# A change to a kernel

A Trainium2 kernel in raw Bass. Each change is traced through the code before it is run; then its result is given, and at the end why.

## The inputs

From the reference program:

~~~python
D_MODEL = 1024
BATCH = 1
SEQ = 1024
DEPTH = 1
DEC_BATCH = 8
DEC_SEQ = 4
PAST_LEN = 1024
PAGE_SIZE = 128
MLA_HEADS = 8
MLA_NOPE = 64
MLA_ROPE = 32
MLA_V = 64
MLA_Q_LORA = 256
MLA_KV_LORA = 128
MLA_SCALE = (MLA_NOPE + MLA_ROPE) ** -0.5
Q_BLOCK = 128
RET_HEADS = 4
RET_DK = 128
RET_DV = 128
RET_CHUNK = 128
N_EXPERTS = 64
N_GROUPS = 8
TOPK_GROUPS = 4
TOP_K = 6
EXPERT_FF = 256
SHARED_FF = 256
ROUTED_SCALE = 2.5
MOE_BLOCK = 128
ROPE_BASE = 10000.0
LN_EPS = 1e-5
RMS_EPS = 1e-6
DEEPNORM_ALPHA = (2 * DEPTH) ** 0.25
DEEPNORM_BETA = (8 * DEPTH) ** -0.25
IN_SPLITS = (MLA_Q_LORA, MLA_KV_LORA, MLA_ROPE, RET_HEADS * RET_DK, RET_HEADS * RET_DK,
             RET_HEADS * RET_DV, RET_HEADS * RET_DV, D_MODEL, D_MODEL)
IN_WIDTH = sum(IN_SPLITS)
kernel_name = 'hybrid_mla_retention_moe_deepnorm_step'
~~~

The reference program's inputs, by name, type and shape:

~~~text
x_prompt: float32 [1, 1024, 1024]
x_sample: float32 [8, 4, 1024]
cache_ckv: float32 [80, 128, 128]
cache_krope: float32 [80, 128, 32]
state_ret: float32 [8, 4, 128, 128]
page_table: int32 [8, 8]
w_in: float32 [1024, 4512]
q_norm_g: float32 [256]
w_q_up: float32 [256, 768]
kv_norm_g: float32 [128]
w_uk: float32 [128, 512]
w_uv: float32 [128, 512]
ret_gn_g: float32 [512]
w_mla_o: float32 [512, 1024]
w_ret_o: float32 [512, 1024]
w_out: float32 [1024, 1024]
ln1_g: float32 [1024]
ln1_b: float32 [1024]
w_router: float32 [1024, 64]
router_bias: float32 [64]
w_exp_gate: float32 [64, 1024, 256]
w_exp_up: float32 [64, 1024, 256]
w_exp_down: float32 [64, 256, 1024]
w_sh_gate: float32 [1024, 256]
w_sh_up: float32 [1024, 256]
w_sh_down: float32 [256, 1024]
ln2_g: float32 [1024]
ln2_b: float32 [1024]
~~~

## The kernel

This version passes the check below. Parts that the changes do not touch are left out, as marked.

~~~python
from contextlib import ExitStack
import concourse.bass as bass
from concourse import mybir
ALU = mybir.AluOpType
ACT = mybir.ActivationFunctionType
F32 = mybir.dt.float32
F32R = mybir.dt.float32r
I32 = mybir.dt.int32
U32 = mybir.dt.uint32
AX = mybir.AxisListType
P = 128
D = 1024
KD = D // P
NT = 9
TOK = NT * P
IN_W = 4512
GATE_W = 2560
CW = 244
NCHUNK = (IN_W - GATE_W) // CW
XT = 1056
TC = XT // 3
QL, KVL, ROPE, NOPE, VD, HEADS = 256, 128, 32, 64, 64, 8
HALF = ROPE // 2
# ... lines 24 to 42 left out
def project(nc, passed, banks, x_hi, x_lo, gw_sb, gw_in, gates, rot, rot_in, a_rot, ident, id_in, a_ident, xT, w_in, w_gate, proj):
    with ExitStack() as ctx:
        sb = lambda n, s, d=F32: ctx.enter_context(nc.sbuf_tensor(n, s, d))
        sem = lambda n: ctx.enter_context(nc.semaphore(n))
# ... lines 47 to 51 left out
        w_hi = sb("w_hi", [P, 2, KD, CW], F32R)
# ... lines 53 to 59 left out
        ps, ps_short = banks[:, 2:6, :], banks[:, 6, :]
# ... lines 61 to 80 left out
        def _(sp):
# ... lines 82 to 93 left out
            with sp.Fori(0, NCHUNK // 2 - 1) as r:
                for c in range(2):
                    split, by_dve, by_act = sp.snap(r * 4 + (2 * c + 2)), sp.snap(r * 8 + (4 + 4 * c)), sp.snap(r * 8 + (4 + 4 * c))
# ... lines 97 to 124 left out
        def _(pool):
# ... lines 126 to 131 left out
        def _(pe):
# ... lines 133 to 160 left out
        def evac(eng, op, par, free, out, r, between):
            for j in range(par, 16, 2):
# ... lines 163 to 166 left out
                op(o_sb[:, c, t, :], ps[:, j % 4, 0:CW]).then_inc(out, 1)
# ... lines 168 to 177 left out
        def _(dve):
            v = nc.vector
            def split_weights(c, n):
                for h in range(2):
                    at = slice(h * H, (h + 1) * H)
                    dve.wait_ge(w_rounded, n + h)
                    v.tensor_tensor(w_lo[:, c, at], w_sb[:, c, at], w_hi[:, c, at].bitcast(F32), ALU.subtract).then_inc(w_split, 1)
            def residue(t):
                dve.wait_ge(x_rounded, t + 1)
                v.tensor_tensor(x_lo[:, :, rows(t)], x_sb[:, :, rows(t)], x_hi[:, :, rows(t)].bitcast(F32), ALU.subtract).then_inc(x_split, 1)
# ... lines 188 to 190 left out
            v.tensor_tensor(w_lo[:, 0, 0:H], w_sb[:, 0, 0:H], w_hi[:, 0, 0:H].bitcast(F32), ALU.subtract).then_inc(w_split, 1)
            residue(0)
            dve.wait_ge(w_rounded, 2)
            v.tensor_tensor(w_lo[:, 0, H:], w_sb[:, 0, H:], w_hi[:, 0, H:].bitcast(F32), ALU.subtract).then_inc(w_split, 1)
            for t in range(1, NT):
                residue(t)
            def body(r, last=False):
                def between(j):
# ... lines 199 to 204 left out
                    elif j in (6, 10) and last:
                        n = (j - 6) // 4
                        dve.wait_ge(gw_rounded, n + 1)
                        v.tensor_tensor(gw_lo[:, n], gw_sb[:, n], gw_hi[:, n].bitcast(F32), ALU.subtract).then_inc(gw_split, 1)
# ... lines 209 to 213 left out
        def _(act):
            s_ = nc.scalar
            def round_weights(c, n_in):
                act.wait_ge(w_in_sem[c], n_in)
                act.sem_inc(passed, 1)
                for h in range(2):
                    s_.copy(w_hi[:, c, h * H:(h + 1) * H], w_sb[:, c, h * H:(h + 1) * H]).then_inc(w_rounded, 1)
            def rounded(t):
# ... lines 222 to 224 left out
                s_.copy(x_hi[:, :, rows(t)], x_sb[:, :, rows(t)]).then_inc(x_rounded, 1)
# ... lines 226 to 230 left out
            s_.copy(w_hi[:, 0, 0:H], w_sb[:, 0, 0:H]).then_inc(w_rounded, 1)
            rounded(0)
            act.wait_ge(w_in_sem[0], 16)
            s_.copy(w_hi[:, 0, H:], w_sb[:, 0, H:]).then_inc(w_rounded, 1)
            for t in range(1, NT):
                rounded(t)
            def body(r, last=False):
                def between(j):
# ... lines 239 to 244 left out
                    elif j in (5, 7) and last:
                        n = (j - 5) // 2
                        act.wait_ge(gw_in[n], 16)
                        s_.copy(gw_hi[:, n], gw_sb[:, n]).then_inc(gw_rounded, 1)
                evac(act, s_.copy, 1, free_by_act, act_out, r, between)
            with act.Fori(0, NCHUNK // 2 - 1) as r:
                body(r)
            body(NCHUNK // 2 - 1, last=True)
            s_.activation(warm[:], warm[:], ACT.Sigmoid).then_inc(warmed, 1)
def attention(nc, passed, banks, cq_at, mixT, oT, pages, early, ident, ckv, krp, nxt, a, proj, retT, gateT):
    with ExitStack() as ctx:
        sb = lambda n, s, d=F32: ctx.enter_context(nc.sbuf_tensor("t_" + n, s, d))
        sem = lambda n: nc.alloc_semaphore("t_" + n)
        GS = DB // 2
        qg = sb("qg", [P, 2])
        ckvT = sb("ckvT", [P, XT])
        wuv = sb("wuv", [P, HEADS * VD])
        qT = sb("qT", [P, HEADS, XT])
        kT = sb("kT", [P, HEADS, S])
        sums = sb("sums", [P, HEADS, 8])
        rinv = sb("rinv", [P, HEADS, 8])
        rb = sb("rb", [P, 4, 2, VD])
        krs = sb("krs", [ROPE, NS])
        qlat = sb("qlat", [P, DB, HEADS, DQ])
        qrs = sb("qrs", [ROPE, DB, HEADS, DQ])
# ... lines 270 to 272 left out
        nmax = sb("nmax", [P, 2, 2])
        rec = sb("rec", [P, 512])
        prob = sb("prob", [P, 2, S + NS])
        st_s = sb("st_s", [P, 2, 8])
        s_new = sb("s_new", [P, NS])
        olat_n = sb("olat_n", [P, KVL])
        olat = sb("olat", [P, HEADS, DB, DQ])
        ptab = sb("ptab", [1, DB * 8], I32)
        turned = sb("turned", [P, 16, 512])
        turned_flat = turned[:].rearrange("p a b -> p (a b)")
        cq = nc.alloc_sbuf_tensor_at("t_cq", [P, NT, QL], F32, offset=cq_at)
        rt = turned_flat[:, NT * (QL + KVL):NT * (QL + KVL) + 4 * TC].rearrange("p (a s c) -> p a s c", a=2, s=2)
        pTs = early[:, 0:8 * P].rearrange("p (j n) -> p j n", n=P)
        pTs_new = early[0:NS, 9 * P:10 * P]
        page_both = pages[:, 0:8192].rearrange("p (s j c) -> p s j c", s=GS, j=8)
        page_kvT, page_kv = page_both[:, :, :, 0:P], page_both[:, :, :, P:2 * P]
        page_krT = pages[:, 8192:9216]
        cqT = pages[:, 0:2 * XT].rearrange("p (k t) -> p k t", k=2)
        cos4 = pages[:, 2112:2112 + XT]
        sin4 = pages[:, 3168:3168 + XT]
        w_q = pages[:, 4224:6272].rearrange("p (k b n) -> p k b n", k=2, b=8)
        w_uk = pages[:, 6272:6784]
# ... lines 295 to 305 stand in the diff
        block = ctx.enter_context(nc.Block())
        pv = proj.rearrange("(t p) n -> p t n", p=P)
        PARTS = ((0, 512), (512, 512), (S, NS))
        CONSTS = 3
        short = lambda p: [((2 * p, 2 * p + 1), i) for i in range(4)]
        long = lambda p: [((2 * p + r,), i) for i in range(4, 8) for r in range(2)]
        ITEMS = short(0) + long(0) + short(1) + long(1)[0:2] + [("s", 0)] + long(1)[2:] + short(2) + long(2) + short(3) + long(3)[0:2] + [("s", 1)] + long(3)[2:]
# ... lines 313 to 320 left out
        after = lambda m: first[m] + n_groups(m)
# ... lines 322 to 326 left out
        def bank(j):
            return pS[:, j, :] if j < 4 else pT[:, j - 4, :] if j < 6 else pO[:, j - 6, :]
# ... lines 329 to 339 left out
            q0 = (i % 4) * P
            base = 0 if i < 4 else 8 * (ITEMS[m][0][0] % 2)
            return turned[:, base + 4 * g:base + 4 * g + n, q0:q0 + P]
        def turned_from(m, g):
            n, b = len(blocks(m, g)), (first[m] + g) % 2
            if is_s(m) and g == 2:
                return pT[0:NS, b, 0:P]
# ... lines 347 to 353 stand in the diff
            sp.dma_start(cos4, a["rope_q"][0]).then_inc(w_in_s, 16)
            sp.dma_start(sin4, a["rope_q"][1]).then_inc(w_in_s, 16)
            sp.dma_start(wukT, a["w_ukT_h"].rearrange("h p n -> p h n")).then_inc(w_in_s, 16)
            sp.dma_start(mask[:], a["causal"]).then_inc(const_in, 16)
            sp.dma_start(smask[:], a["causal_s"]).then_inc(const_in, 16)
            sp.dma_start(ptab[:], a["page_table"].rearrange("(o b) j -> o (b j)", o=1)).then_inc(ptab_in, 16)
            sp.wait_ge(ptab_in, 16)
# ... lines 361 to 363 left out
            def load_rope(one, s, j):
                sp.dma_start(page_krT[ROPE * s:ROPE * (s + 1), j * P:(j + 1) * P], a["cache_kropeT"][one].rearrange("a p c -> p (a c)")).then_inc(kvT_in, 16)
# ... lines 366 to 368 left out
            def load_pages(g):
                for s in range(GS):
                    for j in range(8):
                        n = (g * GS + s) * 8 + j
                        one = page_of(g, s, j)
                        if n == 0:
                            sp.wait_ge(r_mul, 12)
                            sp.sem_inc(passed, 1)
                            sp.wait_ge(n_ok, 24)
                            sp.sem_inc(passed, 1)
                            sp.wait_ge(ql_mm, 1)
                            sp.sem_inc(passed, 1)
                        if g and s == 0 and j == 0:
                            sp.wait_ge(s_done, at_s[0] + 1)
                            sp.sem_inc(passed, 1)
                            sp.wait_ge(sv_done, 1)
                            sp.sem_inc(passed, 1)
# ... lines 386 to 390 left out
            r_raw, w_raw, sg, r_in, w_in, sg_in = nxt
            sp.wait_ge(s_done, at_s[1] + 1)
            sp.wait_ge(sv_done, 2)
            for j in range(2):
                sp.dma_start(w_raw[:, j], a["w_mix"][j]).then_inc(w_in[j], 16)
            for k in range(4):
                sp.dma_start(r_raw[:, k], retT[k * P:(k + 1) * P, :]).then_inc(r_in, 16)
            for s in range(2):
                sp.dma_start(sg[:, s], gateT[D * s:D * s + P, :]).then_inc(sg_in, 16)
        @block.gpsimd
        def _(pool):
# ... lines 402 to 404 left out
            pool.wait_ge(krT_ok, 2)
            g.tensor_copy(kT[64:96, 1:HEADS, :], kT[64:96, 0:1, :].broadcast_to([32, HEADS - 1, S])).then_inc(kr_spread, 1)
            pool.wait_ge(kr_spread, 1)
            pool.wait_ge(bd_clear, 1)
            pool.wait_ge(qrs_ok, 1)
            for b in range(DB):
# ... lines 411 to 413 left out
                g.tensor_copy(bd[ROPE * s:ROPE * (s + 1), b // GS, 32 * s:32 * s + 32], qrs[:, b].rearrange("p h q -> p (h q)")).then_inc(bd_ok, 1)
# ... lines 415 to 422 left out
        def _(dve):
            v = nc.vector
            for u in range(8):
                p, c = u // 2, u % 2
                dve.wait_ge(k_mm, u + 1)
                v.tensor_copy(kT[0:64, 2 * p + 1, c * 512:(c + 1) * 512], bank(u % 8)[64:P]).then_inc(k_dve, 1)
            for t in range(1, 8, 2):
                dve.wait_ge(v_mm, t + 1)
                v.tensor_copy(v_all[:, t, :], bank(t % 8)).then_inc(v_dve, 1)
            def turned_parts(x):
# ... lines 433 to 435 left out
                if x == 0:
                    dve.wait_ge(w_in_s, 64)
                for s, tab in enumerate((cos4, sin4)):
                    dve.wait_ge(r_mm, 2 * x + s + 1)
                    v.tensor_tensor(rt[:, x % 2, s], bank((30 + 8 * c + 4 + 2 * r + s) % 8)[:, 0:TC], tab[:, at], ALU.mult).then_inc(r_mul, 1)
# ... lines 441 to 452 left out
            def sample_queries():
# ... lines 454 to 456 left out
                v.tensor_copy(qlat[:], bank(55 % 8)[:, 0:HEADS * NS].rearrange("p (h b q) -> p b h q", h=HEADS, b=DB)).then_inc(ql_ok, 1)
# ... lines 458 to 490 left out
            def normalise(m):
# ... lines 492 to 494 left out
                v.tensor_tensor(oT[:, p, 512 * c:512 * (c + 1)], pO[:, c, :], rec[:], ALU.mult).then_inc(o_ok, 1)
# ... lines 496 to 501 left out
            def sample_out(g):
                dve.wait_ge(sv_done, g + 1)
                dve.wait_ge(ssum, 2 * g + 2)
                v.tensor_scalar(olat_n[:], pO[:, 1, 0:KVL], st_s[:, g, 6:7], None, ALU.mult).then_inc(on_ok, 1)
            dve.wait_ge(const_in, 16 * CONSTS)
# ... lines 507 to 528 left out
            for r in range(2):
                v.tensor_copy(oT[VD * r:VD * (r + 1), :, S:XT], pO[0:64, 0, 0:HEADS * NS].rearrange("p (k r n) -> p k r n", r=2, n=NS)[:, :, r, :]).then_inc(os_ok, 1)
        @block.scalar
        def _(act):
            s_ = nc.scalar
            for g, (lo, w) in enumerate(PARTS):
                s_.copy(ckvT[:, lo:lo + w], bank(2 + g)[:, 0:w]).then_inc(ckvT_ok, 1)
            for g, (lo, w) in enumerate(PARTS):
                dst = kT[64:96, 0, lo:lo + w] if g < 2 else krs[:]
                s_.copy(dst, bank(5 + g)[64:96, 0:w]).then_inc(krT_ok, 1)
            for u in range(8):
                p, c = u // 2, u % 2
                act.wait_ge(k_mm, u + 1)
                s_.copy(kT[0:64, 2 * p, c * 512:(c + 1) * 512], bank(u % 8)[0:64]).then_inc(k_act, 1)
            for t in range(0, 8, 2):
                act.wait_ge(v_mm, t + 1)
                s_.copy(v_all[:, t, :], bank(t % 8)).then_inc(v_act, 1)
            act.wait_ge(const_in, 16 * CONSTS)
            for u in range(6):
                arr, (lo, w) = u // 3, PARTS[u % 3]
                act.wait_ge(cq_T, u + 1)
                s_.activation(cqT[:, arr, lo:lo + w], bank(u % 8)[:, 0:w], ACT.Copy, scale=qg[:, arr:arr + 1]).then_inc(cqT_ok, 1)
            for c in range(3):
                at = slice(c * TC, (c + 1) * TC)
                for p in range(4):
                    act.wait_ge(n_mm, 4 * c + p + 1)
                    for r in range(2):
                        s_.activation(qT[0:64, 2 * p + r, at], bank((30 + 8 * c + p) % 8)[64 * r:64 * r + 64, 0:TC], ACT.Copy, scale=SCALE).then_inc(n_ok, 1)
# ... lines 557 to 581 left out
            def sample_turned(g):
                act.wait_ge(ot_done, g + 1)
                s_.copy(olat[:, :, GS * g:GS * (g + 1), :].rearrange("p h b q -> p b h q"),
                        pO[:, 1, 384:512].rearrange("p (b h q) -> p b h q", b=GS, h=HEADS)).then_inc(ot_ok, 1)
# ... lines 586 to 595 left out
            spread(M - 1)
        @block.tensor
        def _(pe):
            t_ = nc.tensor
            def turn(u, src, rows, part, done):
                lo = 4 * part
                for t in range(lo, min(lo + 4, NT)):
# ... lines 603 to 609 stand in the diff
                    pe.wait_ge(ckvT_ok, u + 1)
# ... lines 611 to 616 stand in the diff
                t_.matmul(bank(t % 8), ckvT[:, t * P:(t + 1) * P], wuv[:], start=True, stop=True).then_inc(v_mm, 1)
            for u in range(6):
                pe.wait_ge(v_act, (u + 2) // 2)
                pe.wait_ge(v_dve, (u + 1) // 2)
                turn(24 + u, lambda t: cq[:, t, (u // 3) * P:(u // 3 + 1) * P], P, u % 3, cq_T)
            pe.wait_ge(v_act, 4)
            pe.wait_ge(v_dve, 4)
            pe.wait_ge(cqT_ok, 6)
            pe.wait_ge(w_in_s, 64)
            for c in range(3):
                at = slice(c * TC, (c + 1) * TC)
                for x in range(8):
# ... lines 629 to 633 left out
                    for k in range(2):
                        mm = t_.matmul(bank((30 + 8 * c + x) % 8)[:, 0:TC], w_q[:, k, x, :], cqT[:, k, at], start=k == 0, stop=k == 1)
                    mm.then_inc(n_mm if x < 4 else r_mm, 1)
            pe.wait_ge(n_ok, 24)
            for h in range(HEADS):
                mm = t_.matmul(bank(55 % 8)[:, h * NS:(h + 1) * NS], wukT[:, h, :], qT[0:64, h, S:XT], start=True, stop=True)
# ... lines 640 to 642 left out
            pe.wait_ge(kr_spread, 1)
            def scores(m):
# ... lines 645 to 662 left out
                pe.wait_ge(r_ok, 8 * (((i + 1) * P - 1) // TC + 1))
# ... lines 664 to 708 left out
            def sample_values(g):
                evacuated(at_s[g])
                pe.wait_ge(smax, 4 * g + 1)
                for j in range(9):
                    for b in range(GS):
# ... lines 714 to 716 left out
                        else:
                            mm = t_.matmul(out, pTs_new[:, 32 * b:32 * b + 32], ckv[0:NS, 8, :], start=False, stop=True)
                mm.then_inc(sv_done, 1)
            def sample_turn(g):
                pe.wait_ge(on_ok, g + 1)
                t_.transpose(pO[:, 1, 384:512], olat_n[:], ident[:]).then_inc(ot_done, 1)
# ... lines 723 to 733 left out
                        sample_values(g)
                    if m == at_s[g] + 3:
                        sample_turn(g)
            values(M - 1)
            spread(M - 1)
            pe.wait_ge(o_ok, len(ends) - 1)
# ... lines 740 to 745 stand in the diff
        sem = lambda n: nc.alloc_semaphore("r_" + n)
        HR = 4
        cq_at = nc.sbuf_base
        raw_qk = sb("raw_qk", [P, 2, NT, P])
        raw_q, raw_k = raw_qk[:, 0], raw_qk[:, 1]
        cq = raw_qk[:].rearrange("p a t c -> p (a t c)").rearrange("p (t c) -> p t c", t=NT)
        lat_kr = sb("lat_kr", [P, NT, ROPE])
        lat_rot = sb("lat_rot", [P, 2, NT, HALF])
        lat_g = sb("lat_g", [P, KVL])
        lat_s = sb("lat_s", [P, 2, NT])
        raw_v = sb("raw_v", [P, NT, P])
        dmask = sb("dmask", [P, P])
        dmask_s = sb("dmask_s", [NS, NS])
        qdec = sb("qdec", [P, TOK])
        cols = sb("cols", [P, 11])
        st_in = sb("st_in", [P, DB, P])
        st_out = sb("st_out", [P, DB, P])
        tqk = sb("tqk", [P, 2, 2, NT, 64])
# ... lines 764 to 784 left out
        on = sb("on", [P, NT, P])
        gng = sb("gng", [P, HR])
        gw_hi, gw_lo, gate_ps, gw_rounded, gw_split, g_mm = first
        g_out = sb("g_out", [P, 2, XT])
        srg = sb("srg", [P, 2, XT])
        rT = sb("rT", [P, XT])
        ps = [banks[:, 2 + i, :] for i in range(6)] + gate_ps
        g_stored = [sem(f"g_stored{c}") for c in range(2)]
        rq_in, rk_in, rv_in, head_in, pl, dv, q_rot, k_rot, k_dec, turned, ev, qd_ok, att_mm, att_ok, kv_mm, kv_ok, o_mm, \
            os_mm, qs_ok, var_ok, rstd_ok, nb_ok, norm_ok, state_out, sto_ok, g_ev, sig_ok, srg_ok, \
            r_turned, r_ev, r_out, gng_in, lat_in, lat_dv, lat_var, lat_rstd, ckv_ok, kr_ok, lat_out, cq_in, cq_dv, cq_var, cq_rstd = [sem(n) for n in (
                "rq_in rk_in rv_in head_in pl dv q_rot k_rot k_dec turned ev qd_ok att_mm att_ok kv_mm kv_ok o_mm "
                "os_mm qs_ok var_ok rstd_ok nb_ok norm_ok state_out sto_ok g_ev sig_ok srg_ok "
                "r_turned r_ev r_out gng_in lat_in lat_dv lat_var lat_rstd ckv_ok kr_ok lat_out cq_in cq_dv cq_var cq_rstd").split()]
        block = ctx.enter_context(nc.Block())
        pv = proj.rearrange("(t p) n -> p t n", p=P)
        R0 = QL + KVL + ROPE
        CH = 5
        UNITS = 3 * CH
        NCH = HR * CH
        @block.sync
        def _(sp):
            def head_consts(h):
                sp.dma_start(dmask[:], a["dmask"][h]).then_inc(head_in, 16)
# ... lines 809 to 812 left out
            def gate_weights(n):
                sp.wait_ge(gw_rounded, n - 1)
                sp.wait_ge(gw_split, n - 1)
                sp.dma_start(gw_sb[:, n % 2], a["w_gate"][n]).then_inc(gw_in[n % 2], 16)
# ... lines 817 to 829 left out
            def turned_out(h):
                sp.wait_ge(r_ev, 3 * h + 3)
                sp.dma_start(retT[h * P:(h + 1) * P, :], rT[:]).then_inc(r_out, 16)
            for h in range(HR):
                for i in range(2, CH):
# ... lines 835 to 838 left out
                    if h == 0 and i == 3:
                        sp.dma_start(gng[:], a["ret_gn_gT"]).then_inc(gng_in, 16)
                        sp.dma_start(ckv, pv[:, :, QL:QL + KVL]).then_inc(lat_in, 16)
                        sp.dma_start(lat_kr[:], pv[:, :, QL + KVL:R0]).then_inc(lat_in, 16)
                        sp.dma_start(lat_rot[:].rearrange("p s t c -> p (s t c)"), a["rope16"]).then_inc(lat_in, 16)
                        sp.dma_start(lat_g[:], a["kv_norm_g"].partition_broadcast(P)).then_inc(lat_in, 16)
                    if i == 3 and h == HR - 1:
                        sp.wait_ge(q_rot, 6 * HR)
                        sp.wait_ge(k_rot, 6 * HR)
                        sp.dma_start(cq, pv[:, :, 0:QL]).then_inc(cq_in, 16)
                    if i == 2 and h + 1 < HR:
                        sp.wait_ge(q_rot, 6 * h + 6)
                        raw(0, h + 1)
                        sp.wait_ge(k_rot, 6 * h + 6)
                        raw(1, h + 1)
                if h + 1 < HR:
                    gate_weights(CH * (h + 1))
                stores(h)
                if h == 2:
                    sp.wait_ge(ckv_ok, 1)
                    sp.dma_start(out_ckv_p.rearrange("(t p) c -> p t c", p=P), ckv[:, 0:8, :]).then_inc(lat_out, 16)
                    sp.dma_start(out_ckv_s, ckv[0:NS, 8, :]).then_inc(lat_out, 16)
                    sp.wait_ge(kr_ok, 2)
                    sp.dma_start(out_kr_p.rearrange("(t p) c -> p t c", p=P), krp[:, 0:8, NOPE:]).then_inc(lat_out, 16)
                    sp.dma_start(out_kr_s, krp[0:NS, 8, NOPE:]).then_inc(lat_out, 16)
                if h + 1 < HR:
                    sp.wait_ge(o_mm, 2 * h + 2)
                    sp.wait_ge(k_dec, 2 * h + 2)
                    raw(2, h + 1)
                    sp.wait_ge(norm_ok, 9 * h + 9)
                    head_consts(h + 1)
                    gate_weights(CH * (h + 1) + 1)
            turned_out(HR - 1)
            sp.wait_ge(state_out, 32 * HR)
            sp.wait_ge(r_out, 16 * HR)
            sp.wait_ge(lat_out, 64)
        @block.gpsimd
        def _(pool):
            g = nc.gpsimd
            g.memset(mhalf[:], -0.5).then_inc(pl, 1)
            g.memset(on[:, 8, :], 0.0).then_inc(pl, 1)
            g.memset(mv[:], 1.0).then_inc(pl, 1)
            g.memset(krp, 0.0).then_inc(pl, 1)
            g.memset(qd_s[:], 0.0).then_inc(pl, 1)
            pool.wait_ge(rot_in, 16)
            pool.wait_ge(pl, 5)
            cos, sin = rot[:, 0], rot[:, 1]
            for h in range(HR):
# ... lines 887 to 906 left out
                if h == 1:
                    pool.wait_ge(lat_var, 1)
                    g.tensor_tensor(lat_s[:, 1, :], lat_s[:, 0, :], mhalf[:], ALU.pow).then_inc(lat_rstd, 1)
            pool.wait_ge(cq_var, 1)
            g.tensor_tensor(cq_s[:, 1, :], cq_s[:, 0, :], mhalf[:], ALU.pow).then_inc(cq_rstd, 1)
        @block.vector
        def _(dve):
            v = nc.vector
            cos, sin = rot[:, 0], rot[:, 1]
            def split(n):
                if n < NCH:
                    dve.wait_ge(gw_rounded, n + 1)
                    v.tensor_tensor(gw_lo[:, n % 2], gw_sb[:, n % 2], gw_hi[:, n % 2].bitcast(F32), ALU.subtract).then_inc(gw_split, 1)
            def rotate(h):
                if h == 0:
                    dve.wait_ge(rot_in, 16)
# ... lines 923 to 935 left out
            def swish(h):
                for c in range(3):
# ... lines 938 to 940 left out
                    v.tensor_tensor(srg[:, h % 2, at], srg[:, h % 2, at], ps[6 + u % 2][:, 0:TC], ALU.mult).then_inc(srg_ok, 1)
            def gained(h):
                dve.wait_ge(gng_in, 16)
                dve.wait_ge(srg_ok, 3 * h + 3)
                dve.wait_ge(r_out, 16 * h)
                for g in range(3):
                    n = 512 if g < 2 else NS
                    dve.wait_ge(r_turned, 3 * h + g + 1)
                    at = slice(512 * g, 512 * g + n)
                    v.scalar_tensor_tensor(rT[:, at], ps[2 + g][:, 0:n], gng[:, h:h + 1], srg[:, h % 2, at], ALU.mult, ALU.mult).then_inc(r_ev, 1)
            def latents_key():
                sq = tq[:].rearrange("p a t c -> p (a t c)").rearrange("p (t c) -> p t c", t=NT)
                t16 = tq[:].rearrange("p a t c -> p (a t c)")[:, 0:4 * NT * HALF].rearrange("p (a t c) -> p a t c", a=4, t=NT)
                dve.wait_ge(lat_in, 64)
                dve.wait_ge(q_rot, 12)
                v.tensor_tensor(sq, ckv, ckv, ALU.mult).then_inc(lat_dv, 1)
                dve.wait_ge(lat_dv, 1)
                v.tensor_reduce(lat_s[:, 0, :], sq, AX.X, ALU.add).then_inc(lat_dv, 1)
                dve.wait_ge(lat_dv, 2)
                v.tensor_scalar(lat_s[:, 0, :], lat_s[:, 0, :], 1.0 / KVL, RMS_EPS, ALU.mult, ALU.add).then_inc(lat_var, 1)
                x1, x2 = lat_kr[:, :, 0:HALF], lat_kr[:, :, HALF:ROPE]
                v.tensor_tensor(t16[:, 0], x1, lat_rot[:, 0], ALU.mult).then_inc(lat_dv, 1)
                v.tensor_tensor(t16[:, 1], x2, lat_rot[:, 1], ALU.mult).then_inc(lat_dv, 1)
                v.tensor_tensor(t16[:, 2], x2, lat_rot[:, 0], ALU.mult).then_inc(lat_dv, 1)
                v.tensor_tensor(t16[:, 3], x1, lat_rot[:, 1], ALU.mult).then_inc(lat_dv, 1)
                dve.wait_ge(lat_dv, 6)
                dve.wait_ge(pl, 5)
                v.tensor_tensor(krp[:, :, NOPE:NOPE + HALF], t16[:, 0], t16[:, 1], ALU.subtract).then_inc(kr_ok, 1)
                v.tensor_tensor(krp[:, :, NOPE + HALF:], t16[:, 2], t16[:, 3], ALU.add).then_inc(kr_ok, 1)
            def latents_norm():
                dve.wait_ge(lat_rstd, 1)
                v.tensor_tensor(ckv, ckv, lat_s[:, 1, :].unsqueeze(2).broadcast_to([P, NT, KVL]), ALU.mult).then_inc(lat_dv, 1)
                dve.wait_ge(lat_dv, 7)
                v.tensor_tensor(ckv, ckv, lat_g[:].unsqueeze(1).broadcast_to([P, NT, KVL]), ALU.mult).then_inc(ckv_ok, 1)
                dve.wait_ge(kr_ok, 2)
            for h in range(HR):
# ... lines 977 to 994 left out
                for g in range(2):
                    dve.wait_ge(att_mm, h * 3 + g + 1)
                    v.tensor_tensor(attT[:, 4 * g:4 * g + 4, :], ps[2 + g][:].rearrange("p (c n) -> p c n", n=P), dmask[:].unsqueeze(1).broadcast_to([P, 4, P]), ALU.mult).then_inc(att_ok, 1)
# ... lines 998 to 1050 left out
        def _(act):
# ... lines 1052 to 1057 left out
            def unit(h, u):
                i, c = u // 3, u % 3
                at = slice(c * TC, (c + 1) * TC)
                bank = ps[6 + (UNITS * h + u) % 2][:, 0:TC]
# ... lines 1062 to 1109 left out
            for c in range(2):
                act.wait_ge(g_stored[c], 16 * (HR * (CH - 1) // 2))
        @block.tensor
        def _(pe):
            t_ = nc.tensor
            def freed(u):
# ... lines 1116 to 1118 left out
                else:
                    pe.wait_ge(g_ev, (UNITS - 3) * h + j - 2)
            def gates(h, lo, hi):
# ... lines 1122 to 1133 left out
            def turn_out(h):
                pe.wait_ge(norm_ok, 9 * h + 9)
                for g in range(3):
# ... lines 1137 to 1139 left out
                    mm.then_inc(r_turned, 1)
            for h in range(HR):
# ... lines 1142 to 1146 left out
                for g in range(6):
                    src, part = (qr, kr)[g // 3], g % 3
                    if g == 0:
                        pe.wait_ge(id_in, 16)
# ... lines 1151 to 1174 left out
                pe.wait_ge(r_ev, 3 * h)
# ... lines 1176 to 1180 left out
                t_.matmul(ps[4][0:NS, 0:NS], kT[:, S:S + NS], qT[:, S:S + NS], start=True, stop=True).then_inc(att_mm, 1)
# ... lines 1182 to 1208 left out
                gates(h, 8, 9)
                pe.wait_ge(kv_ok, h * 8 + 4)
                keys_values(1)
                gates(h, 9, 11)
                outputs(1)
                if h < HR - 1:
                    gates(h, 11, UNITS)
            gates(HR - 1, 11, 13)
            turn_out(HR - 1)
            gates(HR - 1, 13, UNITS)
            def turned_latents(out, src, rows, part):
                lo = 4 * part
                for t in range(lo, min(lo + 4, NT)):
                    n = P if t < 8 else NS
                    t_.transpose(out[0:rows, (t - lo) * P:(t - lo) * P + n], src[0:n, t, :], ident[0:n, 0:n])
            pe.wait_ge(ckv_ok, 1)
            pe.wait_ge(kr_ok, 2)
            pe.wait_ge(sto_ok, HR)
            pe.wait_ge(kv_ok, 8 * HR)
            pe.wait_ge(r_ev, 3 * HR)
            for part in range(3):
# ... lines 1230 to 1235 stand in the diff
        sb = lambda n, s, d=F32: ctx.enter_context(nc.sbuf_tensor("x_" + n, s, d))
        sem = lambda n: nc.alloc_semaphore("x_" + n)
        wo_hi, wo_lo = wo
        wo_raw = oT.rearrange("p k t -> p (k t)")[:, 0:KD * 512].rearrange("p (k n) -> p k n", k=KD)
        oT_hi = sb("oT_hi", [P, 4, XT], F32R)
        oT_lo = sb("oT_lo", [P, 4, XT], F32R)
        rT_hi = sb("rT_hi", [P, 4, XT], F32R)
        rT_lo = sb("rT_lo", [P, 4, XT], F32R)
        r_raw, w_raw, sg0, r_in, w_in_s, sg0_in = nxt
        w_hi = sb("w_hi", [P, 2, 8, P], F32R)
        w_lo = sb("w_lo", [P, 2, 8, P], F32R)
        sg = (sg0, sb("sg1", [P, 2, XT]))
        t1 = pages[:, 5632 + 2 * XT:5632 + 2 * XT + 2 * TC].rearrange("p (u n) -> p u n", u=2)
        t2 = pages[:, 4224:4224 + 2 * TC].rearrange("p (u n) -> p u n", u=2)
        A = [ctx.enter_context(nc.psum_tensor(f"x_A{i}", [P, 512], F32)) for i in range(3)]
        B = [ctx.enter_context(nc.psum_tensor(f"x_B{i}", [P, 512], F32)) for i in range(3)]
        filled, o_hi_ok, o_lo_ok, r_hi_ok, r_lo_ok, w_hi_ok, w_lo_ok, a_done, b_done, ta_ok, tb_ok, mixed, \
            wo_in, wo_hi_ok, wo_lo_ok = [sem(n) for n in (
                "filled o_hi_ok o_lo_ok r_hi_ok r_lo_ok w_hi_ok w_lo_ok a_done b_done ta_ok tb_ok mixed "
                "wo_in wo_hi_ok wo_lo_ok").split()]
        sg_in = (sg0_in, sem("sg_in1"))
        block = ctx.enter_context(nc.Block())
        @block.sync
        def _(sp):
            def gates(j):
                for s in range(2):
                    sp.dma_start(sg[j % 2][:, s], gateT[D * s + j * P:D * s + (j + 1) * P, :]).then_inc(sg_in[j % 2], 16)
            gates(1)
            def weights(j):
                sp.wait_ge(w_hi_ok, 2 * j - 3)
                sp.wait_ge(w_lo_ok, 2 * j - 3)
                sp.dma_start(w_raw[:, j % 2], a["w_mix"][j]).then_inc(w_in_s[j % 2], 16)
# ... lines 1268 to 1274 left out
            sp.dma_start(pages[:, 0:KD * 512].rearrange("p (k n) -> p k n", k=KD), a["w_out"].rearrange("(k p) n -> p k n", p=P)[:, :, 512:D]).then_inc(wo1_in, 16)
            for j in range(2, KD):
                if j > 2:
                    weights(j)
                sp.wait_ge(ta_ok, 3 * (j - 1))
# ... lines 1280 to 1282 left out
        def _(pool):
# ... lines 1284 to 1289 left out
        def _(act):
            s_ = nc.scalar
            def weights(j, q):
                act.wait_ge(w_in_s[j % 2], 16 * (j // 2) + 16)
                act.wait_ge(b_done, 3 * max(j - 1, 0))
                s_.copy(w_hi[:, j % 2, 4 * q:4 * q + 4], w_raw[:, j % 2, 4 * q:4 * q + 4]).then_inc(w_hi_ok, 1)
# ... lines 1296 to 1300 left out
            for k in range(4):
                s_.copy(oT_hi[:, k], oT[:, k]).then_inc(o_hi_ok, 1)
# ... lines 1303 to 1312 left out
        def _(dve):
            v = nc.vector
            def weights(j, q):
                at = slice(4 * q, 4 * q + 4)
                dve.wait_ge(w_hi_ok, 2 * j + q)
                v.tensor_tensor(w_lo[:, j % 2, at], w_raw[:, j % 2, at], w_hi[:, j % 2, at].bitcast(F32), ALU.subtract).then_inc(w_lo_ok, 1)
# ... lines 1319 to 1321 left out
            def first_product(j, c):
# ... lines 1323 to 1328 left out
                v.tensor_tensor(t1[:, u % 2], sg[j % 2][:, 0, at], A[u % 3][:, 0:TC], ALU.mult).then_inc(ta_ok, 1)
            def second_product(j, c):
# ... lines 1331 to 1333 left out
                v.tensor_tensor(t2[:, u % 2], sg[j % 2][:, 1, at], B[u % 3][:, 0:TC], ALU.mult).then_inc(tb_ok, 1)
                dve.wait_ge(ta_ok, u + 1)
                dve.wait_ge(tb_ok, u + 1)
                v.tensor_tensor(mixT[:, j, at], t1[:, u % 2], t2[:, u % 2], ALU.add).then_inc(mixed, 1)
# ... lines 1338 to 1341 left out
            def o_part(k):
                dve.wait_ge(o_hi_ok, k + 1)
                v.tensor_tensor(oT_lo[:, k], oT[:, k], oT_hi[:, k].bitcast(F32), ALU.subtract).then_inc(o_lo_ok, 1)
# ... lines 1345 to 1367 left out
        def _(pe):
# ... lines 1369 to 1375 left out
            def a_part(j, c):
# ... lines 1377 to 1381 left out
                if u >= 3:
                    pe.wait_ge(ta_ok, u - 2)
                part(A[u % 3], 0, oT_hi, oT_lo, j, c).then_inc(a_done, 1)
# ... lines 1385 to 1391 left out
            pe.wait_ge(w_in_s[0], 16)
            for c in range(3):
                for k in range(4):
                    mm = t_.matmul(A[c][:, 0:TC], w_raw[:, 0, k, :], oT[:, k, c * TC:(c + 1) * TC], start=k == 0, stop=k == 3)
                mm.then_inc(a_done, 1)
            pe.wait_ge(w_lo_ok, 1)
            for k in range(4):
                pe.wait_ge(r_lo_ok, k + 1)
                for c in range(3):
                    at = slice(c * TC, (c + 1) * TC)
                    for s, (w, x) in enumerate(((w_hi, rT_hi), (w_hi, rT_lo), (w_lo, rT_hi))):
                        mm = t_.matmul(B[c][:, 0:TC], w[:, 0, 4 + k, :], x[:, k, at], start=k == 0 and s == 0, stop=k == 3 and s == 2)
                    if k == 3:
                        mm.then_inc(b_done, 1)
            for j in range(1, KD):
# ... lines 1407 to 1412 stand in the diff
        sem = lambda n: nc.alloc_semaphore("m_" + n)
        G = 3
        xg, lst, list_u, list_w, g_idx, x_in_e, lists_ok, g_ok, hb_out, z_out = ready
        m_hi, m_lo, z, hb = m_parts
        wo_hi, wo_lo, wo1_hi, wo1_lo = wo_parts
        w_gu = pages[:, 0:KD * 512].rearrange("p (k n) -> p k n", k=KD)
        w_sd = pages[:, 4096:4096 + 2 * D].rearrange("p (k n) -> p k n", k=2)
        w_r = sb("w_r", [P, KD, NE])
        g1, b1 = early[:, 0:D], early[:, D:2 * D]
        aT = pages[:, 6144:6144 + 2 * XT].rearrange("p (k n) -> p k n", k=2)
        sgg = pages[:, 8256:8256 + 2 * TC].rearrange("p (k n) -> p k n", k=2)
# ... lines 1424 to 1467 left out
        (w_in_s, c_in, x_in, pl, wo1_hi_ok, wo1_lo_ok, m_hi_ok, m_lo_ok, y_done, z_ok, st, var_ok, rstd_ok,
         scaled, h_ok, h_out, turned, hT_ok, r_done, sc_ok, rt, rt_alone, rk_done, tot_done, slot_ok, listed, gu_done, sgg_ok, a1_ok, act_ok, d_done,
         base_ok, base_out, bk, meta_out, lst_in, lists_T, y_raw) = [sem(n) for n in (
# ... lines 1471 to 1473 left out
        x_in_s = [sem(f"x_in{s}") for s in range(3)]
        h_out_s = [sem(f"h_out{s}") for s in range(3)]
        hb_in = [sem(f"hb_in{s}") for s in range(3)]
# ... lines 1477 to 1487 left out
        def _(sp):
# ... lines 1489 to 1498 left out
            sp.dma_start(w_r[:], a["w_router"].rearrange("(k p) n -> p k n", p=P)).then_inc(w_in_s, 16)
            sp.dma_start(w_sd, a["w_sh_down"].rearrange("(k p) n -> p k n", p=P)).then_inc(w_in_s, 16)
# ... lines 1501 to 1503 left out
            sp.dma_start(w_gu[:, :, 0:256], a["w_sh_gate"].rearrange("(k p) n -> p k n", p=P)).then_inc(w_in_s, 16)
            sp.dma_start(w_gu[:, :, 256:512], a["w_sh_up"].rearrange("(k p) n -> p k n", p=P)).then_inc(w_in_s, 16)
# ... lines 1506 to 1524 left out
        def _(pool):
# ... lines 1526 to 1549 left out
        def _(act):
# ... lines 1551 to 1602 left out
        def _(dve):
# ... lines 1604 to 1799 left out
        def _(pe):
# ... lines 1801 to 1917 left out
def experts(nc, passed, begun, acc_in, pages, ident, wb, gu_in, ready, w_d, d_in, early, ln2_in, a, h_rows, tok_list, meta, base):
    with ExitStack() as ctx:
        sb = lambda n, s, d=F32: ctx.enter_context(nc.sbuf_tensor("e_" + n, s, d))
        sem = lambda n: ctx.enter_context(nc.semaphore("e_" + n))
# ... lines 1922 to 1935 left out
        A = ctx.enter_context(nc.psum_tensor("e_A", [P, 512], F32))
# ... lines 1937 to 1954 left out
        def _(sp):
# ... lines 1956 to 1990 left out
        def _(pool):
# ... lines 1992 to 2022 left out
        def _(act):
# ... lines 2024 to 2063 left out
        def _(dve):
# ... lines 2065 to 2120 left out
        def _(pe):
# ... lines 2122 to 2173 left out
def finish(nc, pages, acc_in, early, ln2_in, out_p, out_s):
    with ExitStack() as ctx:
        sb = lambda n, s, d=F32: ctx.enter_context(nc.sbuf_tensor("c_" + n, s, d))
        sem = lambda n: ctx.enter_context(nc.semaphore("c_" + n))
# ... lines 2178 to 2185 left out
        pl, sum_ok, shift_ok, sq_ok, var_ok, rstd_ok, gained, out_ok, o_out = [sem(n) for n in "pl sum_ok shift_ok sq_ok var_ok rstd_ok gained out_ok o_out".split()]
        block = ctx.enter_context(nc.Block())
        @block.sync
        def _(sp):
# ... lines 2190 to 2197 left out
        def _(pool):
# ... lines 2199 to 2204 left out
        def _(act):
# ... lines 2206 to 2220 left out
        def _(dve):
# ... lines 2222 to 2243 left out
def program(nc, a, o):
    def dram(name, shape, dt=F32):
        return nc.dram_tensor("d_" + name, shape, dt).ap()
    proj = dram("proj", (TOK, IN_W - GATE_W))
    retT = dram("retT", (512, XT))
    gateT = dram("gateT", (2 * D, XT))
# ... lines 2250 to 2253 left out
    with nc.semaphore("passed") as passed, ExitStack() as whole:
        gw_in, gu_in, x_in, hb_out, d_in, w_mix_in = [[whole.enter_context(nc.semaphore(f"{n}{s}")) for s in range(c)] for n, c in
                                      (("gw_in", 2), ("gu_in", 4), ("x_in_e", 4), ("hb_out", 3), ("d_in", 4), ("w_mix_in", 2))]
        acc_in = [whole.enter_context(nc.semaphore(f"acc_in{t}")) for t in range(NT)]
        id_in, lists_ok, g_ok, z_out, gw_rounded, gw_split, g_mm, rot_in, r_in, sg0_in, wo1_in, ln2_in, x_turned, xT_act, xT_dve, gu_done = [whole.enter_context(nc.semaphore(n)) for n in "id_in lists_ok g_ok z_out gw_rounded gw_split g_mm rot_in r_in sg0_in wo1_in ln2_in x_turned xT_act xT_dve e_gu_done".split()]
        front = whole.enter_context(ExitStack())
        banks = front.enter_context(nc.psum_tensor("banks", [P, 8, 512], F32))
        ident = whole.enter_context(nc.sbuf_tensor("ident", [P, P], F32))
        early = whole.enter_context(nc.sbuf_tensor("early", [P, 2 * D], F32))
        ckv = early[:, 0:NT * KVL].rearrange("p (t c) -> p t c", t=NT)
        krp = early[:, NT * KVL:NT * (KVL + NOPE + ROPE)].rearrange("p (t c) -> p t c", t=NT)
        with (nc.sbuf_tensor("x_hi", [P, KD, XT], F32R) as x_hi, nc.sbuf_tensor("x_lo", [P, KD, XT], F32R) as x_lo,
              nc.sbuf_tensor("gw_sb", [P, 2, KD, P], F32) as gw_sb, nc.sbuf_tensor("gw_hi", [P, 2, KD, P], F32R) as gw_hi,
              nc.sbuf_tensor("gw_lo", [P, 2, KD, P], F32R) as gw_lo, nc.sbuf_tensor("rot", [P, 2, NT, 64], F32) as rot):
            gates = (gw_hi, gw_lo, [banks[:, 0, :], banks[:, 1, :]], gw_rounded, gw_split, g_mm)
            project(nc, passed, banks, x_hi, x_lo, gw_sb, gw_in, gates, rot, rot_in, a["rope64"], ident, id_in, a["ident"], a["xT"], a["w_in"], a["w_gate"], proj)
            with nc.cleanup_on_exit():
                cq_at = retention(nc, passed, banks, x_hi, x_lo, gw_sb, gw_in, gates, rot, rot_in, ident, id_in, ckv, krp, a, proj, retT, gateT, o["ret_p"], o["ret_s"],
                          o["ckv_p"], o["ckv_s"], o["kr_p"], o["kr_s"])
        with nc.sbuf_tensor("mixT", [P, KD, XT], F32) as mixT, ExitStack() as ctx:
            oT = mixT[:, 4:8, :]
            pages = ctx.enter_context(nc.sbuf_tensor("pages", [P, 9216], F32))
            w_d = mixT[:].rearrange("p k t -> p (k t)")[:, 0:8 * D].rearrange("p (s k n) -> p s k n", s=4, k=2)
            nxt = (pages[:, 0:4 * XT].rearrange("p (k t) -> p k t", k=4), early[:].rearrange("p (j k n) -> p j k n", j=2, k=8),
                   pages[:, 5632:5632 + 2 * XT].rearrange("p (s t) -> p s t", s=2), r_in, w_mix_in, sg0_in)
            with nc.cleanup_on_exit():
                attention(nc, passed, banks, cq_at, mixT, oT, pages, early, ident, ckv, krp, nxt, a, proj, retT, gateT)
            front.close()
            wo, wb, m_parts, xg = [], [], [], []
            def halves(c):
                for part in ("hi", "lo"):
                    at = nc.sbuf_base
                    wo.append(ctx.enter_context(nc.sbuf_tensor(f"wo{c}_{part}", [P, KD, 512], F32R)))
                    wb.append(nc.alloc_sbuf_tensor_at(f"wb{len(wb)}", [P, 2, KD, FF], F32, offset=at))
            halves(0)
            with nc.cleanup_on_exit():
                mixing(nc, passed, mixT, oT, pages, nxt, wo, wo1_in, a, gateT, h_rows, base, tok_list)
            halves(1)
            for part in ("hi", "lo"):
                at = nc.sbuf_base
                m_parts.append(ctx.enter_context(nc.sbuf_tensor(f"m_{part}", [P, 2, KD, P], F32R)))
                for q in range(2):
                    xg.append(nc.alloc_sbuf_tensor_at(f"xg{len(xg)}", [P, D], F32, offset=at + 4 * D * q))
# ... lines 2297 to 2303 left out
            begun = (GX, pages[:, 0:2 * D].rearrange("p (c k n) -> p c k n", c=2, k=KD), x_turned, xT_act, xT_dve, gu_done)
            with nc.cleanup_on_exit():
                trunk(nc, passed, begun, mixT, ident, early, wo, m_parts, wb, gu_in, ready, pages, wo1_in, w_d, d_in, a, h_rows, base, tok_list, meta)
            experts(nc, passed, begun, acc_in, pages, ident, wb, gu_in, ready, w_d, d_in, early, ln2_in, a, h_rows, tok_list, meta, base)
            finish(nc, pages, acc_in, early, ln2_in, o["y_p"], o["y_s"])
# ... lines 2309 to 2391 left out
~~~

## The check

Each version is built for the chip and then run in the instruction-level simulator with its race detector on. The run must end, and the outputs must be finite and agree with the reference within bounds. A version can fail by a data race, a semaphore race, a deadlock, NaN or inf, wrong values, a read of memory that it has not written, or a refusal by the build. The simulator fills memory that was never written with NaN and refuses most reads of bytes that still belong to an earlier tile.

## Change 1, to the kernel above

~~~diff
--- before.py
+++ after.py
@@ -295,11 +295,11 @@
         wukT = pages[0:NOPE, 6784:7808].rearrange("p (h n) -> p h n", h=HEADS)
         v_all = mixT[:, 0:4, :].rearrange("p k t -> p (k t)")[:, 0:8 * HEADS * VD].rearrange("p (t n) -> p t n", t=8)
         pS, pT, pO = banks[:, 0:4, :], banks[:, 4:6, :], banks[:, 6:8, :]
-        (const_in, ptab_in, w_kv_in, w_in_s, ckvT_ok, krT_ok, kr_spread,
+        (const_in, ptab_in, w_kv_in, w_uk_in, w_in_s, ckvT_ok, krT_ok, kr_spread,
          k_mm, k_act, k_dve, v_mm, v_act, v_dve, cq_T, cqT_ok, n_mm, n_ok, r_mm, r_mul, r_ok, ql_mm, ql_ok, qrs_ok, bd_ok, bd_clear, rinv_ok, rb_ok,
          s_done, masked, max_done, exp_done, pt_done, pt_act, pt_dve, o_done, o_ok, smax, ssum, sv_done, on_ok, ot_done, ot_ok,
          os_done, os_ok, kvT_in) = [sem(n) for n in (
-            "const_in ptab_in w_kv_in w_in ckvT_ok krT_ok kr_spread "
+            "const_in ptab_in w_kv_in w_uk_in w_in ckvT_ok krT_ok kr_spread "
             "k_mm k_act k_dve v_mm v_act v_dve cq_T cqT_ok n_mm n_ok r_mm r_mul r_ok ql_mm ql_ok qrs_ok bd_ok bd_clear rinv_ok rb_ok "
             "s_done masked max_done exp_done pt_done pt_act pt_dve o_done o_ok smax ssum sv_done on_ok ot_done ot_ok "
             "os_done os_ok kvT_in").split()]
@@ -347,7 +347,7 @@
             return pT[:, b, 0:n * P].rearrange("p (b n) -> p b n", n=P)
         @block.sync
         def _(sp):
-            sp.dma_start(w_uk, a["w_uk"]).then_inc(w_kv_in, 16)
+            sp.dma_start(w_uk, a["w_uk"]).then_inc(w_uk_in, 16)
             sp.dma_start(wuv[:], a["w_uv"]).then_inc(w_kv_in, 16)
             sp.dma_start(qg[:], a["q_norm_gT"]).then_inc(const_in, 16)
             sp.dma_start(w_q.rearrange("p k b n -> p (k b n)"), a["w_q_ext"]).then_inc(w_in_s, 16)
@@ -603,7 +603,9 @@
                     n = P if t < 8 else NS
                     mm = t_.transpose(bank(u % 8)[0:rows, (t - lo) * P:(t - lo) * P + n], src(t)[0:n], ident[0:n, 0:n])
                 mm.then_inc(done, 1)
-            pe.wait_ge(w_kv_in, 32)
+            for _ in range(18):
+                t_.transpose(bank(0)[:, 0:P], ident[:], ident[:])
+            pe.wait_ge(w_uk_in, 16)
             for u in range(8):
                 p, c = u // 2, u % 2
                 if u < 3:
@@ -611,6 +613,7 @@
                 if u >= 5:
                     pe.wait_ge(krT_ok, u - 4 if u < 8 else 3)
                 t_.matmul(bank(u % 8), w_uk[:, p * P:(p + 1) * P], ckvT[:, c * 512:(c + 1) * 512], start=True, stop=True).then_inc(k_mm, 1)
+            pe.wait_ge(w_kv_in, 16)
             for t in range(8):
                 pe.wait_ge(k_act, t + 1)
                 pe.wait_ge(k_dve, t + 1)
@@ -740,6 +743,8 @@
             for h in range(HEADS):
                 mm = t_.matmul(pO[0:64, 0, h * NS:(h + 1) * NS], wuv[:, h * VD:(h + 1) * VD], olat[:, h].rearrange("p b q -> p (b q)"), start=True, stop=True)
             mm.then_inc(os_done, 1)
+            for _ in range(6):
+                t_.transpose(pS[:, 0, 0:P], ident[:], ident[:])
 def retention(nc, passed, banks, x_hi, x_lo, gw_sb, gw_in, first, rot, rot_in, ident, id_in, ckv, krp, a, proj, retT, gateT, out_ret_p, out_ret_s, out_ckv_p, out_ckv_s, out_kr_p, out_kr_s):
     with ExitStack() as ctx:
         sb = lambda n, s, d=F32: ctx.enter_context(nc.sbuf_tensor("r_" + n, s, d))
@@ -1230,6 +1235,9 @@
                 turned_latents(ps[part], ckv, P, part)
             for part in range(3):
                 turned_latents(ps[3 + part], krp, 96, part)
+            pe.wait_ge(g_ev, HR * (UNITS - 3) - 1)
+            for _ in range(12):
+                t_.transpose(ps[6 + (HR * UNITS) % 2][:, 0:P], ident[:], ident[:])
     return cq_at
 def mixing(nc, passed, mixT, oT, pages, nxt, wo, wo1_in, a, gateT, h_rows, base, tok_list):
     with ExitStack() as ctx:
@@ -1407,6 +1415,9 @@
                 for c in range(3):
                     a_part(j, c)
                     b_part(j, c)
+            pe.wait_ge(ta_ok, 3 * KD - 2)
+            for k in range(4):
+                t_.matmul(A[0][:, 0:TC], w_hi[:, 1, k, :], oT_hi[:, k, 0:TC], start=k == 0, stop=k == 3)
 def trunk(nc, passed, begun, mixT, ident, early, wo_parts, m_parts, wb, gu_in, ready, pages, wo1_in, w_d, d_in, a, h_rows, base, tok_list, meta):
     with ExitStack() as ctx:
         sb = lambda n, s, d=F32: ctx.enter_context(nc.sbuf_tensor("m_" + n, s, d))
~~~

### Trace

1. The hunks in order.
   - Attention, two places: a new semaphore name `w_uk_in` goes into the tuple and the string.
   - Attention, SP: the `w_uk` load increments `w_uk_in` and no longer `w_kv_in`.
   - Attention, PE start: 18 transposes of `ident` into `bank(0)[:, 0:P]`, then a wait of `w_uk_in` 16 in place of `w_kv_in` 32.
   - Attention, PE: `w_kv_in` 16 before the value matmuls.
   - Attention, PE end: six transposes into `pS[:, 0, 0:P]`.
   - Retention, PE end: a wait on `g_ev`, then 12 transposes into `ps[6 + (HR * UNITS) % 2]`.
   - Mixing, PE end: a wait on `ta_ok`, then four matmuls into `A[0]`.

2. Semaphore names. The tuple reads `const_in, ptab_in, w_kv_in, w_uk_in, w_in_s, ckvT_ok`. The string reads "const_in ptab_in w_kv_in w_uk_in w_in ckvT_ok". The new name stands fourth in both, so no later name shifts. One more semaphore is small against the 256 on the core, of which some are reserved.

3. The split loads. Does each consumer wait for its own bytes?
   - `w_uk` has one load of +16 on `w_uk_in`, and PE waits for 16 before the eight key matmuls that read it.
   - `wuv` has one load of +16 on `w_kv_in`, and PE waits for 16 before `t_.matmul(bank(t % 8), ckvT[...], wuv[:], ...)`.
   - The last use of `wuv`, the matmuls into `pO[0:64, 0]`, comes later on the same queue.
   - Each semaphore now counts one DMA, so only its full 16 meets the wait. No printed line still waits for `w_kv_in` 32; an unprinted one would hang, but none is shown.

4. The region of `w_uk`, `pages[:, 6272:6784]`, is later overwritten by page loads. Could that now come early? `load_pages` still waits `r_mul` 12, `n_ok` 24 and `ql_mm` 1. All of these follow PE work queued after the key matmuls, so the order stands.

5. The 18 warm-up transposes. `pS` is `banks[:, 0:4, :]`, so `bank(0)` is physical bank 0.
   - Retention leaves the latents in `ps[0..5]`, that is banks 2 to 7. ACT reads them here as `bank(2 + g)` and `bank(5 + g)`, banks 2 to 7. Bank 0 holds nothing that is still wanted.
   - Could a retention engine still be reading bank 0? ACT's first copy in attention has no wait, although the final latent transposes have no increment. The passing design therefore needs the block boundary to complete all engines' work. ACT's gate reads fall before that boundary as well.
   - `ident` is fp32 [128, 128] in SBUF; retention's PE waited for `id_in` before using it. The output is fp32, 128 columns, within one bank.
   - Next on PE, the matmul for u=0 writes bank 0 with `start=True`. The Trainium skill's PSUM page says that matmuls start and complete in program order, so PE's writes land in issue order. All use the whole array, so the row-tile exception does not arise. The start flag clears the bank's bits, and columns 0..511 are overwritten before `k_mm` reaches 1.
   - `for _ in range(18)` binds a local inside the engine function and shadows nothing that is used there.

6. The six transposes at the end of attention go to bank 0 again. Is a score still being read there?
   - The last item's probabilities must be exponentiated before they can be transposed, and `values(M - 1)` consumes those turned blocks. The chain is DVE maximum, ACT exponential, PE turn, values. The detailed waits are in unprinted lines, but the data flow needs them, and both score buffers were read in order on ACT.
   - PE waits only `o_ok` for `len(ends) - 1`, so the last `normalise` may be running. It reads `pO[:, c, :]`, bank 6 or 7, and `rec` in SBUF. Bank 0 is not in it.
   - Might the last `spread(M - 1)` put its broadcast in bank 0, with its reader still going? The printed `after = lambda m: first[m] + n_groups(m)` gives an index just past an item's turned groups, and `turned_from` picks `pT[..., (first[m] + g) % 2]`. That points to a `pT` bank, 4 or 5. The body of `spread` is unprinted, so this is the least closed point.
   - DVE meanwhile reads `pO[0:64, 0]` after `os_done`: bank 6, no clash.

7. The end of retention. CH = 5, UNITS = 15, HR = 4. The bank index is 6 + 60 % 2 = 6, so `gate_ps[0]`, physical bank 0. The wait is 4 * 12 - 1 = 47.
   - Units alternate as `ps[6 + (UNITS * h + u) % 2]`. Global unit 58 (h=3, u=13) used `ps[6]`, and unit 59 used `ps[7]`.
   - The printed rule is `pe.wait_ge(g_ev, (UNITS - 3) * h + j - 2)`. With j=13 and h=3 it gives 36 + 11 = 47. Three units a head go to the swish path and twelve are counted in `g_ev`, so unit 58 is the 47th and unit 59 the 48th.
   - Is 47 reachable? The total is 48, and `gates(HR - 1, 13, UNITS)` was issued earlier on PE, so ACT has all its inputs. There is no cycle.
   - At 47, ACT may still read `ps[7]`, bank 1. A different bank does not collide, by the skill's PSUM page.
   - The latent results in banks 2 to 7 are untouched.

8. Mixing. KD = 8, so the wait is 22. `first_product` runs once per (j, c) and increments `ta_ok`, 24 in all. `A[0]` is used by u = 0, 3, ..., 21; the read for u = 21 is the 22nd increment. The loop's own rule, `pe.wait_ge(ta_ok, u - 2)`, gives 22 for u = 24: the same number.
   - DVE increments in order and is the only printed incrementer. `A[1]` and `A[2]` may still be read, but they are separate banks.
   - Operands: `w_hi[:, 1, 0:4]` holds j = 7, the last write of that slot, which `a_part(7, c)` already used on PE. There is no j = 9 to overwrite it. `oT_hi` is its own tensor, so the `wo_raw` alias of `oT` does not touch it.
   - Both operands are F32R and written by ACT copies. The output is 352 columns of fp32, within one bank; K and M are 128. The group starts at k = 0 and stops at k = 3. Nothing reads `A[0]` afterwards in the printed code.

9. Weighing. Every added write goes to a bank whose last reader is covered: by the block boundary, by `g_ev` 47, by `ta_ok` 22, or by the score, exponential and value chain. No result is read from the added work, so values do not change. The riskiest new access is the six transposes into `pS[:, 0]`, closed by the `values(M - 1)` dependence and by `o_ok` concerning only `pO`. The residue lies in unprinted waits. The forecast is that the version passes.

Verdict before the run: it passes the check (chance of passing: 90 in 100).

### Result

The version passed the check. It also gave the right result on a Trainium2 chip.

## Why change 1 passed

A near version read memory that it had not written, or went out of bounds:

~~~text
RuntimeError: Attempt to read data for sbuf tensor t_w_uk_3991 (id: 80) accessed memory that's potentially conflicting with
  - r_lat (line 746, 
~~~

From that version to this one (the hunks that bear on the fault; 7 others are left out):

~~~diff
--- before.py
+++ after.py
@@ -292,13 +292,13 @@
         sin4 = pages[:, 3168:3168 + XT]
         w_q = pages[:, 4224:6272].rearrange("p (k b n) -> p k b n", k=2, b=8)
-        w_uk = nc.alloc_sbuf_tensor_at("t_w_uk", [P, HEADS * NOPE], F32, offset=front_at[1])
+        w_uk = pages[:, 6272:6784]
         wukT = pages[0:NOPE, 6784:7808].rearrange("p (h n) -> p h n", h=HEADS)
         v_all = mixT[:, 0:4, :].rearrange("p k t -> p (k t)")[:, 0:8 * HEADS * VD].rearrange("p (t n) -> p t n", t=8)
         pS, pT, pO = banks[:, 0:4, :], banks[:, 4:6, :], banks[:, 6:8, :]
-        (const_in, ptab_in, w_kv_in, w_in_s, ckvT_ok, krT_ok, kr_spread,
+        (const_in, ptab_in, w_kv_in, w_uk_in, w_in_s, ckvT_ok, krT_ok, kr_spread,
          k_mm, k_act, k_dve, v_mm, v_act, v_dve, cq_T, cqT_ok, n_mm, n_ok, r_mm, r_mul, r_ok, ql_mm, ql_ok, qrs_ok, bd_ok, bd_clear, rinv_ok, rb_ok,
          s_done, masked, max_done, exp_done, pt_done, pt_act, pt_dve, o_done, o_ok, smax, ssum, sv_done, on_ok, ot_done, ot_ok,
          os_done, os_ok, kvT_in) = [sem(n) for n in (
-            "const_in ptab_in w_kv_in w_in ckvT_ok krT_ok kr_spread "
+            "const_in ptab_in w_kv_in w_uk_in w_in ckvT_ok krT_ok kr_spread "
             "k_mm k_act k_dve v_mm v_act v_dve cq_T cqT_ok n_mm n_ok r_mm r_mul r_ok ql_mm ql_ok qrs_ok bd_ok bd_clear rinv_ok rb_ok "
             "s_done masked max_done exp_done pt_done pt_act pt_dve o_done o_ok smax ssum sv_done on_ok ot_done ot_ok "
@@ -348,4 +348,5 @@
         @block.sync
         def _(sp):
+            sp.dma_start(w_uk, a["w_uk"]).then_inc(w_uk_in, 16)
             sp.dma_start(wuv[:], a["w_uv"]).then_inc(w_kv_in, 16)
             sp.dma_start(qg[:], a["q_norm_gT"]).then_inc(const_in, 16)
@@ -603,4 +604,7 @@
                     mm = t_.transpose(bank(u % 8)[0:rows, (t - lo) * P:(t - lo) * P + n], src(t)[0:n], ident[0:n, 0:n])
                 mm.then_inc(done, 1)
+            for _ in range(18):
+                t_.transpose(bank(0)[:, 0:P], ident[:], ident[:])
+            pe.wait_ge(w_uk_in, 16)
             for u in range(8):
                 p, c = u // 2, u % 2
@@ -751,10 +755,7 @@
         raw_q, raw_k = raw_qk[:, 0], raw_qk[:, 1]
         cq = raw_qk[:].rearrange("p a t c -> p (a t c)").rearrange("p (t c) -> p t c", t=NT)
-        uk_at = nc.sbuf_base
-        lat = sb("lat", [P, 2 * NT * ROPE + KVL])
-        lat_kr = lat[:, 0:NT * ROPE].rearrange("p (t c) -> p t c", t=NT)
-        lat_rot = lat[:, NT * ROPE:2 * NT * ROPE].rearrange("p (s t c) -> p s t c", s=2, t=NT)
-        lat_g = lat[:, 2 * NT * ROPE:]
-        w_uk = lat[:, 0:HEADS * NOPE]
+        lat_kr = sb("lat_kr", [P, NT, ROPE])
+        lat_rot = sb("lat_rot", [P, 2, NT, HALF])
+        lat_g = sb("lat_g", [P, KVL])
         lat_s = sb("lat_s", [P, 2, NT])
         raw_v = sb("raw_v", [P, NT, P])
@@ -851,7 +852,4 @@
                         sp.wait_ge(k_rot, 6 * HR)
                         sp.dma_start(cq, pv[:, :, 0:QL]).then_inc(cq_in, 16)
-                        sp.wait_ge(ckv_ok, 1)
-                        sp.wait_ge(kr_ok, 2)
-                        sp.dma_start(w_uk, a["w_uk"]).then_inc(uk_in, 16)
                     if i == 2 and h + 1 < HR:
                         sp.wait_ge(q_rot, 6 * h + 6)
~~~

The added bank writes could break the kernel if a reader of the bank were still running. `pe.wait_ge(ta_ok, 3 * KD - 2)` is 22, the last read of `A[0]`. The `g_ev` wait is 47, the last read of `ps[6]`. Warm-up writes in `bank(0)` are overwritten by the u=0 matmul with `start=True`; the PSUM skill page says matmuls complete in program order.

The near version shows the other risk, who writes `w_uk`. There retention loaded it through `w_uk = lat[:, 0:HEADS * NOPE]`, inside `r_lat`, while attention read `t_w_uk`, allocated at `front_at[1]`, which the message shows to overlap `r_lat`; the load in attention is a line that this version adds. The message names both: the bytes still counted as `r_lat`'s. The check's stated refusal of a read of an earlier tile's bytes decides it.

Here `w_uk = pages[:, 6272:6784]` is filled by `sp.dma_start(w_uk, a["w_uk"]).then_inc(w_uk_in, 16)` and PE waits 16 before the first read, so writer and reader share one tensor. `t_cq` keeps a similar alias in this version: retention loads those bytes through `raw_qk`, and no printed attention line writes `t_cq` before PE turns it, yet the version passes. So such an alias is not refused in every case, and what sets the two apart is not shown. Whether the near version's bytes were right on a chip was not run.

The trace in hindsight. Step 3 decided it for the loads: one +16 DMA on each semaphore, waited in full. Steps 7 and 8 decided it for the added PE writes: 36 + 13 - 2 = 47, and 21 + 1 = 22.



Step 6 rested on left-out lines: the bank of `spread(M - 1)`, and the waits between scores, exponentials and values. Step 5 inferred the block boundary. The pass settles these for the simulator, and the chip run gave a right result. Step 3 gave the 16-count wait but not the point that the load and the matmuls name one tensor, which is what the near version lacked.

To carry over. When a preload moves into an earlier phase's buffer and is read later through a second tensor at the same offset, a right load and wait may not be enough: the check may refuse the read unless a write under the reader's name precedes it. When one semaphore is split in two, check that each consumer waits for its own load's full count.
